# Hybrid attention and convolution block followed by a product-key expert layer

A Trainium2 kernel in Tile, and a series of changes to it. Each change is traced through the code, then its result is given.

After attention, convolution and the query projection, the top-k selection gives each token its experts among 16384. The first `TG` = 160 tokens fetch their experts by indirect DMA into "gt" tiles and accumulate in `gacc`. The other `TD` = 352 tokens run densely: `u_block` multiplies 128 experts at a time by `hd` and applies Gelu, `w_block` multiplies by the gates stored in `g_dram` and splits the product into a "W" tile, and `v_group` multiplies by the rows of `expert_v` in chunks of `CH` = 8 blocks. `split` stores a high part and a remainder in F32R, and `PASSES` names the three products that the tensor engine adds in PSUM. The first `RUN` blocks run before the chunk loop and park their Gelu results in "W" slots or in `gacc`; tracked dependencies between tile accesses order the engines, and a slot is released after the last access of its tile.

## The inputs

The reference program's inputs, by name, type and shape:

~~~text
x: float32 [1, 512, 2048]
c: float32 [1, 2048]
positions: int32 [1, 512]
w_ada: float32 [1, 2048, 12288]
b_ada: float32 [1, 12288]
norm1_g: float32 [1, 2048]
w_in: float32 [1, 2048, 6144]
conv_w: float32 [1, 3, 1024]
q_norm_g: float32 [1, 64]
k_norm_g: float32 [1, 64]
lambda_q1: float32 [1, 64]
lambda_k1: float32 [1, 64]
lambda_q2: float32 [1, 64]
lambda_k2: float32 [1, 64]
subln_g: float32 [1, 128]
w_out: float32 [1, 2048, 2048]
norm2_g: float32 [1, 2048]
w_peer_q: float32 [1, 2048, 2048]
sub_keys1: float32 [1, 128, 128]
sub_keys2: float32 [1, 128, 128]
expert_u: float32 [1, 16384, 2048]
expert_v: float32 [1, 16384, 2048]
~~~

## The kernel

This version passes the check below. Parts that the changes do not touch are left out, as marked.

~~~python
import math
from contextlib import ExitStack
import numpy as np
import concourse.bass as bass
import concourse.tile as tile
from concourse import mybir
from concourse.masks import make_identity
F32 = mybir.dt.float32
F32R = mybir.dt.float32r
BF16 = mybir.dt.bfloat16
I32 = mybir.dt.int32
U32 = mybir.dt.uint32
AF = mybir.ActivationFunctionType
OP = mybir.AluOpType
AX = mybir.AxisListType
PSUM = bass.MemoryType.PSUM
ORDER = mybir.DependencyInfo(mybir.DependencyClass.NoSync, mybir.DependencyReason.SCHED_ONLY)
SYNC = mybir.DependencyInfo(mybir.DependencyClass.Sync, mybir.DependencyReason.DATA)
P = 128
T = 512
D = 2048
KC = D // P
NT = T // P
NH = 8
NEXP = 16384
NK = 128
TOPK = 16
CONV = 1024
NORM_EPS = 1e-6
SUBLN_EPS = 1e-5
THETA = 10000.0
LAM_INIT = 0.8 - 0.6 * math.exp(0.0)
TG = 160
TD = T - TG
CH = 8
AHEAD = 2
GB = 32
GBUF = 4
PASSES = ((0, 0), (0, 1), (1, 0))
ADA_LATER = (0, 0, 1, 1, 1, 2, 2, 3, 3, 3, 0)
HEADS = (2, 2, 2, 2)
WO_ORDER = (0, 1, 2, 3, 4, 5, 8, 9, 10, 11, 12, 13, 14, 15, 6, 7)
UR_BUFS = 2
OG_MOD = 2
OG_ACT = 0
FINISH = ((), (0,), (1,), (2, 3))
RUN_MAX = 12
NW = CH + 2
NGE = 8
GE_BUFS = 1
OH_BUFS = (3, 2)
U_POOL = (0, 2)
UTF_BUFS = 2
POOL_G = 1
POOL_W = 1
POOL_V = 1
UT_BUFS = 5
VR_BUFS = 3
VS_BUFS = 4
STAGES = ((0, 2), (2, 2), (4, 4), (8, 4), (12, 4))
CAND = ((0, 1, 16), (1, 2, 8), (2, 4, 5), (4, 8, 3), (8, 16, 1))
NCAND = 54
def _two_pi_parts():
    rest, parts = 2.0 * math.pi, []
    for _ in range(3):
        e = math.floor(math.log2(rest)) - 7
        c = math.floor(rest / 2.0 ** e) * 2.0 ** e
        parts.append(c)
        rest -= c
    parts.append(float(np.float32(rest)))
    return parts
def hymba_peer(tc, x, c, positions, w_ada, b_ada, norm1_g, w_in, conv_w, q_norm_g, k_norm_g,
               lambda_q1, lambda_k1, lambda_q2, lambda_k2, subln_g, w_out, norm2_g,
# ... lines 74 to 76 left out
    w_ada, w_in, w_out, w_peer_q = w_ada[0], w_in[0], w_out[0], w_peer_q[0]
    expert_u, expert_v = expert_u[0], expert_v[0]
    def split(dst, src, eng=None):
        hi = nc.scalar.activation(dst[:, 0], src, AF.Copy)
        (eng or nc.vector).tensor_tensor(out=dst[:, 1], in0=src, in1=dst[:, 0].bitcast(F32), op=OP.subtract)
        return hi
    def rows(ap, n):
        return ap.rearrange("(r c) -> r c", r=n)
    def on_all(ap):
        return bass.AP(tensor=ap.tensor, offset=ap.offset, ap=[[0, P]] + list(ap.ap))
    with ExitStack() as ctx:
        const = ctx.enter_context(tc.tile_pool(name="const", bufs=1))
        y_dram = tc.dram_tile([KC, P, T], F32, name="y_dram")
        x1_dram = tc.dram_tile([KC, P, T], F32, name="x1_dram")
        g_dram = tc.dram_tile([TD // GB, NK, NK, GB], F32, name="g_dram")
        h_dram = tc.dram_tile([P, D], F32, name="h_dram")
        a_dram = tc.dram_tile([P, D], F32, name="a_dram")
        ident = const.tile([P, P], F32, name="ident")
        make_identity(nc, ident)
        modc = const.tile([P, 6, KC], F32, name="modc")
        big_ctx = ctx.enter_context(ExitStack())
        early = big_ctx.enter_context(tc.tile_pool(name="early", bufs=1))
        ones = early.tile([P, P], F32, name="ones")
        nc.vector.memset(ones, 1.0)
        eps1 = early.tile([P, 1], F32, name="eps1")
        nc.vector.memset(eps1, NORM_EPS)
        eps2 = early.tile([P, 1], F32, name="eps2")
        nc.vector.memset(eps2, SUBLN_EPS)
        vcol = early.tile([P, P], F32, name="vcol")
        ccol = early.tile([P, 48], F32, name="ccol")
        scol = early.tile([P, KC], F32, name="scol")
        a_col = early.tile([P, 2, KC], F32, name="a_col")
        gsub = early.tile([P, 1], F32, name="gsub")
        big = big_ctx.enter_context(tc.tile_pool(name="big", bufs=1))
        def big_tile(i):
            return big.tile([P, 2, T], F32R, name=f"big{i}")
        pre = ctx.enter_context(ExitStack())
        psX = pre.enter_context(tc.tile_pool(name="psX", bufs=2, space=PSUM))
        gw_ctx = ctx.enter_context(ExitStack())
        gw = gw_ctx.enter_context(tc.tile_pool(name="gw", bufs=2, side="right"))
        wp = pre.enter_context(tc.tile_pool(name="wp", bufs=2))
        def px():
            return psX.tile([P, T], F32, name="px")
        def pm():
            return psM.tile([P, T], F32, name="pm")
        xq_ctx = ExitStack()
        xqp = xq_ctx.enter_context(tc.tile_pool(name="xq", bufs=1, side="right"))
        xq = []
        for cq in range(4):
            xq.append(xqp.tile([P, NT, 512], F32, name=f"xq{cq}"))
            nc.sync.dma_start(xq[cq], x[:, cq * 512:(cq + 1) * 512].rearrange("(i p) d -> p i d", p=P))
        with tc.tile_pool(name="vec", bufs=1) as vec:
            vrow = vec.tile([P, P], F32, name="vrow")
# ... lines 130 to 132 left out
            crow = vec.tile([P, P], F32, name="crow")
# ... lines 134 to 136 left out
            pi_ = vec.tile([4, P], I32, name="pi_")
            nc.sync.dma_start(pi_, rows(positions[0], 4))
            pf_ = vec.tile([4, P], F32, name="pf_")
# ... lines 140 to 150 left out
        def ada(sec, k0, nk):
            n = nk * P
            kk = 1024 // n
            acc = gw.tile([P, n], F32, name="ada_acc")
            c0 = sec * D + k0 * P
            for kq in range(KC // kk):
                wt = gw.tile([P, kk, n], F32, name="ada_w", bufs=3)
                nc.sync.dma_start(wt, w_ada[kq * kk * P:(kq + 1) * kk * P, c0:c0 + n]
                                  .rearrange("(k p) n -> p k n", p=P))
                for k in range(kk):
                    s = scol[:, kq * kk + k:kq * kk + k + 1]
                    if kq == 0 and k == 0:
                        nc.vector.tensor_scalar(acc, wt[:, k], s, None, op0=OP.mult)
                    else:
                        nc.vector.scalar_tensor_tensor(acc, wt[:, k], s, acc, op0=OP.mult, op1=OP.add)
            t = px()
# ... lines 167 to 171 left out
        def gain_col(n, sec, k0, nk):
            s = slice(k0, k0 + nk)
            g0 = 96 + n * KC + k0
            nc.vector.scalar_tensor_tensor(a_col[:, n, s], modc[:, sec, s], 1.0, vcol[:, g0:g0 + nk],
                                           op0=OP.add, op1=OP.mult)
        later = [(sec, k0) for sec in (2, 3, 4, 5) for k0 in range(0, KC, 4)]
        def ada_later(n):
            for _ in range(n):
                if later:
                    sec, k0 = later.pop(0)
                    ada(sec, k0, 4)
                    if sec == 4:
                        gain_col(1, 4, k0, 4)
        def weights(w, r0, nk, c0, n):
            raw = wp.tile([P, nk, n], F32, name="wraw", bufs=4)
            nc.sync.dma_start(raw, w[r0:r0 + nk * P, c0:c0 + n].rearrange("(k p) n -> p k n", p=P))
            ws = wp.tile([P, 2, nk, n], F32R, name="wsp", bufs=3)
            weights.hi = split(ws, raw, nc.gpsimd)
            return ws
        hT = [None] * KC
        att = pre.enter_context(ExitStack())
        qk = att.enter_context(tc.tile_pool(name="qk", bufs=1))
        def qk_tile():
            return qk.tile([P, 4, T], F32, name="qk", bufs=5)
        def qkv_mm(banks, g, k0, last):
            ws = weights(w_in, k0 * P, 2, 3 * CONV + g * 512, 512)
            for k in range(2):
                kk = k0 + k
                for i in range(NT):
                    for n, (a, b) in enumerate(PASSES):
                        nc.tensor.matmul(banks[i], hT[kk][:, a, i * P:(i + 1) * P], ws[:, b, k],
                                         start=(kk == last[0] and n == 0), stop=(kk == last[1] and n == 2))
        ADA_N = list(ADA_LATER)
        raws = [qk_tile() for _ in range(4)]
        with xq_ctx, tc.tile_pool(name="psQ", bufs=6, space=PSUM) as psQ:
            ssx = xqp.tile([P, NT, 4], F32, name="ssx")
            rsx = xqp.tile([P, NT], F32, name="rsx")
# ... lines 209 to 214 left out
            def stage_h(k0, nk):
                cq = k0 // 4
                for k in range(k0, k0 + nk):
                    j = k % 4
                    t = px()
                    for i in range(NT):
                        nc.tensor.transpose(t[:, i * P:(i + 1) * P], xq[cq][:, i, j * P:(j + 1) * P], ident)
                    h = xqp.tile([P, T], F32, name="h", bufs=2)
                    nc.scalar.activation(h, t, AF.Identity, scale=a_col[:, 0, k:k + 1], bias=modc[:, 0, k:k + 1])
                    hT[k] = big_tile(k)
                    split(hT[k], h, nc.gpsimd)
            for sec in range(2):
                ada(sec, *STAGES[0])
            gain_col(0, 1, *STAGES[0])
            for cq in range(4):
                for i in range(NT):
                    nc.scalar.activation(xq[cq][:, i], xq[cq][:, i], AF.Copy, scale=rsx[:, i:i + 1])
                if cq == 0:
                    stage_h(*STAGES[0])
            for st, (k0, nk) in enumerate(STAGES):
                nxt = STAGES[st + 1] if st + 1 < len(STAGES) else None
                for g in range(4):
                    banks = [psQ.tile([P, T], F32, name="pqk") for _ in range(NT)]
                    for kq in range(nk // 2):
                        qkv_mm(banks, g, k0 + kq * 2, (k0, k0 + nk - 1))
                    for i in range(NT):
                        if k0 == 0:
# ... lines 242 to 251 left out
        psM = pre.enter_context(tc.tile_pool(name="psM", bufs=4, space=PSUM))
        psS = pre.enter_context(tc.tile_pool(name="psS", bufs=2, space=PSUM))
        va = att.enter_context(tc.tile_pool(name="va", bufs=1))
        qkt = att.enter_context(ExitStack())
        qt = qkt.enter_context(tc.tile_pool(name="qt", bufs=2))
        vv = va.tile([P, NT, CONV], F32, name="vv")
        tab = va.tile([P, 4, NT, 64], F32, name="tab")
        nlam = va.tile([P, 1], F32, name="nlam")
        identb = va.tile([P, P], BF16, name="identb")
        nc.vector.tensor_copy(identb, ident)
        maskb = va.tile([P, P], BF16, name="maskb")
        io = qt.tile([P, P], F32, name="io", bufs=1)
        nc.gpsimd.iota(io, pattern=[[1, P]], base=0, channel_multiplier=-1, allow_small_or_imprecise_dtypes=True)
        nc.vector.tensor_scalar(maskb, io, 0.0, -1e30, op0=OP.is_gt, op1=OP.mult)
        ang = qt.tile([P, 6, NT, 32], F32, name="ang", bufs=1)
# ... lines 267 to 283 left out
        gg = qt.tile([P, 2, 64], F32, name="gg", bufs=1)
# ... lines 285 to 288 left out
            def gb(lo):
                return gg[:, s, None, lo:lo + 32].to_broadcast([P, NT, 32])
# ... lines 291 to 294 left out
        lm = qt.tile([P, 4, 64], F32, name="lm", bufs=1)
# ... lines 296 to 298 left out
        le = qt.tile([P, 2], F32, name="le", bufs=1)
# ... lines 300 to 304 left out
        def turn(g):
            s = g // 2
            ss = qt.tile([P, NT, 8], F32, name="qss")
            for i in range(NT):
                sq = qt.tile([P, T], F32, name="qsq")
# ... lines 310 to 314 left out
            for i in range(NT):
                r = raws[g][:, i].rearrange("p (h d) -> p h d", d=64)
                nc.vector.tensor_tensor(out=r, in0=r, in1=ss[:, i, :, None].to_broadcast([P, 8, 64]), op=OP.mult)
                m = qt.tile([P, 8, 64], F32, name="qm")
                def tb(j, lo, n):
                    return tab[:, 2 * s + j, i, None, lo:lo + n].to_broadcast([P, 8, n])
# ... lines 321 to 339 left out
        at = att.enter_context(tc.tile_pool(name="at", bufs=2))
        probs = qk_tile()
        def head(h):
            osb = at.tile([P, NT, P], F32, name="osb")
            os_ = at.tile([P, 2, NT], F32, name="os_")
            for i in range(NT):
                w = (i + 1) * P
                pr, z = [], at.tile([P, 6], F32, name="z")
                for m in range(2):
                    sp = psS.tile([P, T], F32, name="sp")
# ... lines 350 to 365 left out
                aT = at.tile([P, T], F32, name="aT")
# ... lines 367 to 372 left out
                sq = at.tile([P, P], F32, name="osq")
# ... lines 374 to 380 left out
            yt = at.tile([P, T], F32, name="yt", bufs=1)
            nc.scalar.activation(yt, t, AF.Copy, scale=gsub)
            nc.sync.dma_start(y_dram[8 + h], yt)
        def conv(cp):
            got = []
            for g in (1, 2, 0):
# ... lines 387 to 395 left out
                for n2 in range(2):
                    if g == 1:
                        cc = at.tile([P, T], F32, name="cc")
# ... lines 399 to 402 left out
                    if g == 2:
                        z = at.tile([P, T + 2], F32, name="cz", bufs=1)
# ... lines 405 to 416 left out
        for cp in range(4):
# ... lines 418 to 420 left out
            if cp == 3:
                gw_ctx.close()
                xy_ctx = ExitStack()
                xy = xy_ctx.enter_context(tc.tile_pool(name="xy", bufs=2, side="right"))
# ... lines 425 to 429 left out
        x1p = wo.enter_context(tc.tile_pool(name="x1p", bufs=1))
        xw = wo.enter_context(tc.tile_pool(name="xw", bufs=2))
        yT = [None] * KC
        order = list(WO_ORDER)
        for k in order:
            yr = xy.tile([P, T], F32, name="yr", bufs=3)
# ... lines 436 to 439 left out
        sqs = x1p.tile([P, T], F32, name="sqs")
        for dg in range(4):
            xr = xy.tile([P, NT, 512], F32, name="xr")
# ... lines 443 to 453 left out
            for j in range(4):
# ... lines 455 to 458 left out
                xs = x1p.tile([P, T], F32, name=f"x1_{k}")
# ... lines 460 to 464 left out
                else:
                    sq = xw.tile([P, T], F32, name="xsq")
                    nc.scalar.activation(sq, xs, AF.Square)
                    nc.gpsimd.tensor_tensor(out=sqs, in0=sqs, in1=sq, op=OP.add)
                x1.append(xs)
        xy_ctx.close()
        t = px()
        nc.tensor.matmul(t, ones, sqs, start=True, stop=True)
        rst = x1p.tile([P, T], F32, name="rst")
        nc.scalar.activation(rst, t, AF.Sqrt, bias=eps1, scale=1.0 / D)
        nc.vector.reciprocal(rst, rst)
        ga = ctx.enter_context(tc.tile_pool(name="ga", bufs=1, side="right"))
        NG = 2 if TG > P else 1
        nb = TG - P
        fold = P // nb if nb else 0
        h2n = ga.tile([P, D], F32, name="h2n")
        h2T = [None] * KC
        for k in range(KC):
            xs = x1[k]
            nc.vector.scalar_tensor_tensor(xs, xs, a_col[:, 1, k:k + 1], rst, op0=OP.mult, op1=OP.mult)
            h2T[k] = big_tile(k)
            sh = modc[:, 3, k:k + 1]
            nc.scalar.activation(h2T[k][:, 0], xs, AF.Identity, bias=sh)
            nc.vector.scalar_tensor_tensor(h2T[k][:, 1], xs, sh, h2T[k][:, 0].bitcast(F32),
                                           op0=OP.add, op1=OP.subtract)
            hg = xw.tile([P, 2 * P], F32, name="hg")
            nc.scalar.activation(hg[:, :TG], xs[:, :TG], AF.Identity, bias=sh)
            for f in range(1, fold):
                nc.gpsimd.tensor_copy(hg[:, P + f * nb:P + (f + 1) * nb], hg[:, P:TG])
            t = px()
            for g in range(NG):
                nc.tensor.transpose(t[:, g * P:(g + 1) * P], hg[:, g * P:(g + 1) * P], ident)
            nc.scalar.activation(h2n[:, k * P:(k + 1) * P], t[:, 0:P], AF.Copy)
            if NG == 2:
                hb = xw.tile([P, P], F32, name="hb")
                nc.scalar.activation(hb, t[:, P:2 * P], AF.Copy)
                nc.sync.dma_start(h_dram[:, k * P:(k + 1) * P], hb)
        wo.close()
        res = ctx.enter_context(tc.tile_pool(name="res", bufs=1, side="right"))
        hd_p = ctx.enter_context(tc.tile_pool(name="hd_p", bufs=1, side="right"))
        op_ctx = ctx.enter_context(ExitStack())
        op_p = op_ctx.enter_context(tc.tile_pool(name="op_p", bufs=1, side="right"))
        tk_ctx = ctx.enter_context(ExitStack())
        tk = tk_ctx.enter_context(tc.tile_pool(name="tk", bufs=2, side="right"))
        keysT = tk.tile([P, 2, P], F32, name="keysT", bufs=1)
        for i, kk in enumerate((sub_keys1, sub_keys2)):
            kr = tk.tile([P, P], F32, name="kr", bufs=1)
# ... lines 512 to 515 left out
        iot = tk.tile([P, NCAND], F32, name="iot", bufs=1)
        nc.gpsimd.iota(iot, pattern=[[1, NCAND]], base=0, channel_multiplier=0, allow_small_or_imprecise_dtypes=True)
        idxf = [tk.tile([P, P], F32, name=f"idxf{i}", bufs=1) for i in range(NT)]
        gate = [(res if i < NG else tk).tile([P, P], F32, name=f"gate{i}", bufs=1) for i in range(NT)]
        hd = [hd_p.tile([P, 2, TD], F32R, name=f"hd{k}") for k in range(KC)]
        def dense_tokens(n, behind):
            k, r = divmod(n, 4)
            q, m = divmod(k, 4)
            t = nc.scalar.activation(hd[4 * m + r][q * 32:(q + 1) * 32],
                                     h2T[k][r * 32:(r + 1) * 32, :, TG:].bitcast(F32), AF.Copy)
            tc.add_manual_dep(t.ins, behind.ins.name, ORDER, reason="work left for the weights")
        def top16(v, ix, s, tmp):
            nc.vector.max(out=v[:, 0:8], in_=s)
            nc.vector.match_replace(out=tmp, in_to_replace=v[:, 0:8], in_values=s, imm_value=-3.0e38)
            nc.vector.max_index(out=ix[:, 0:8], in_max=v[:, 0:8], in_values=s)
            nc.vector.max(out=v[:, 8:16], in_=tmp)
            nc.vector.max_index(out=ix[:, 8:16], in_max=v[:, 8:16], in_values=tmp)
        def select(i, hp, s):
            v = tk.tile([P, 2, 2, 16], F32, name="tkv")
            ix = tk.tile([P, 2, 2, 16], U32, name="tki")
            for h in range(2):
                for m in range(2):
                    tmp = tk.tile([P, P], F32, name="tkt")
                    top16(v[:, h, m], ix[:, h, m], s[:, h, m], tmp)
            xf = tk.tile([P, 2, 2, 16], F32, name="tkf")
            nc.vector.tensor_scalar(xf[:, :, 0], ix[:, :, 0], float(NK), None, op0=OP.mult)
            nc.vector.tensor_copy(xf[:, :, 1], ix[:, :, 1])
            cv = tk.tile([P, 2, NCAND], F32, name="cv")
            ci = tk.tile([P, 2, NCAND], F32, name="ci")
            o = 0
            for (i0, i1, nj) in CAND:
                n = (i1 - i0) * nj
                for eng, dst, src in ((nc.vector, cv, v), (nc.gpsimd, ci, xf)):
                    eng.tensor_tensor(
                        out=dst[:, :, o:o + n].rearrange("p h (i j) -> p h i j", j=nj),
                        in0=src[:, :, 0, i0:i1, None].to_broadcast([P, 2, i1 - i0, nj]),
                        in1=src[:, :, 1, None, 0:nj].to_broadcast([P, 2, i1 - i0, nj]), op=OP.add)
                o += n
            for h in range(2):
                hh = hp * 2 + h
                px_ = tk.tile([P, 16], U32, name="tkp")
                pf = tk.tile([P, 16], F32, name="tkpf")
                tmp = tk.tile([P, NCAND], F32, name="tkt2")
                top16(gate[i][:, hh * 16:hh * 16 + 16], px_, cv[:, h], tmp)
                nc.vector.tensor_copy(pf, px_)
                eq = tk.tile([P, 16, NCAND], F32, name="tkj", bufs=1)
                nc.vector.tensor_tensor(out=eq, in0=iot[:, None, :].to_broadcast([P, 16, NCAND]),
                                        in1=pf[:, :, None].to_broadcast([P, 16, NCAND]), op=OP.is_equal)
                nc.gpsimd.tensor_tensor(out=eq, in0=eq, in1=ci[:, h, None, :].to_broadcast([P, 16, NCAND]), op=OP.mult)
                if hp == 3:
                    nc.gpsimd.tensor_tensor(out=eq[:, :, 0:NCAND // 2], in0=eq[:, :, 0:NCAND // 2],
                                            in1=eq[:, :, NCAND // 2:], op=OP.add)
                    eq = eq[:, :, 0:NCAND // 2]
                nc.vector.tensor_reduce(idxf[i][:, hh * 16:hh * 16 + 16], eq, axis=AX.X, op=OP.add)
        def scores(qs, i, sp, s):
            for j in range(4):
                nc.tensor.matmul(sp[:, j * P:(j + 1) * P], qs[j][:, i * P:(i + 1) * P], keysT[:, j % 2],
                                 start=True, stop=True)
            nc.scalar.activation(s, sp, AF.Copy)
            return s.rearrange("p (h m n) -> p h m n", h=2, m=2)
        for g in range(4):
            banks = [pm() for _ in range(4)]
            for kq in range(8):
                ws = weights(w_peer_q, kq * 256, 2, g * 512, 512)
                for n in range(2):
                    dense_tokens((g * 8 + kq) * 2 + n, weights.hi)
                for k in range(2):
                    kk = kq * 2 + k
                    for j in range(4):
                        for n, (a, b) in enumerate(PASSES):
                            nc.tensor.matmul(banks[j], ws[:, a, k, j * P:(j + 1) * P], h2T[kk][:, b],
                                             start=(kk == 0 and n == 0), stop=(kk == KC - 1 and n == 2))
            qs = []
            for j in range(4):
                q_ = tk.tile([P, T], F32, name=f"pq{j}", bufs=1)
                nc.scalar.activation(q_, banks[j], AF.Copy)
                qs.append(q_)
            if g:
                for i in range(NT):
                    select(i, g - 1, held[i])
            if g < 3:
                held = [scores(qs, i, psS.tile([P, T], F32, name="sp"), tk.tile([P, T], F32, name="tks", bufs=4))
# ... lines 598 to 600 left out
        if NG == 2:
            w = P // fold
            ib = res.tile([P, w], U32, name="ib")
            gb_ = res.tile([P, w], F32, name="gb_")
        def finish_select(i):
            gv = gate[i].rearrange("p (h k) -> p h k", k=16)
            mx = tk.tile([P, 8], F32, name="gmx")
# ... lines 608 to 613 left out
            idxu[i] = (res if i < NG else tk).tile([P, P], U32, name=f"idxu{i}", bufs=1)
            nc.vector.tensor_copy(idxu[i], idxf[i])
            if (i + 1) * P > TG:
                iu = tk.tile([P, 2, P], U32, name="iu")
                fi = tk.tile([P, 2, P], F32, name="fi")
# ... lines 619 to 621 left out
                t = psV.tile([P, 4, P], F32, name="pv")
# ... lines 623 to 625 left out
                opT[i] = op_p.tile([P, 3, P], F32, name=f"opT{i}")
                nc.scalar.activation(opT[i], t[:, 0:3], AF.Copy)
        pre.close()
        big_ctx.close()
        psA = ctx.enter_context(tc.tile_pool(name="psA", bufs=2, space=PSUM))
        psV = ctx.enter_context(tc.tile_pool(name="psV", bufs=6, space=PSUM))
        gp = ctx.enter_context(tc.tile_pool(name="gp", bufs=1))
        wpool = ctx.enter_context(tc.tile_pool(name="wpool", bufs=NW))
        up_ctx = ctx.enter_context(ExitStack())
        up = up_ctx.enter_context(tc.tile_pool(name="up", bufs=2))
        pace = []
        W, GE, G4 = {}, {}, {}
        UT, UR = {}, {}
        gacc = gp.tile([P, D], F32, name="gacc")
        RUN = min(NGE + D // TD, RUN_MAX)
        gts = {}
        def u_turn(n):
            e, q = divmod(n, 4)
            if e >= NK:
                return
            if q == 0:
                UR[0] = up.tile([P, 4, 512], F32, name="ur", bufs=UR_BUFS)
                for s in range(4):
                    nc.sync.dma_start(UR[0][s * 32:(s + 1) * 32],
                                      expert_u[e * P:(e + 1) * P, s * 512:(s + 1) * 512]
                                      .rearrange("(b r) d -> r b d", r=32))
            t = up.tile([P, 4, 4, 32], F32, name="utf", bufs=UTF_BUFS)
            o = q * P
            nc.vector.transpose(t, UR[0][:, :, o:o + P].rearrange("p b (c r) -> p c b r", r=32))
            UT[n] = up.tile([P, 2, 4, P], F32R, name="ut", bufs=UT_BUFS)
            split(UT[n], t.rearrange("p c b r -> p c (b r)"), nc.gpsimd if e < RUN and q in U_POOL else nc.vector)
        def u_block(e, behind=None):
            pa = psA.tile([P, T], F32, name="pa")
            for q in range(4):
                u_turn(e * 4 + q + AHEAD)
                ut = UT.pop(e * 4 + q)
                for j in range(4):
                    k = q * 4 + j
                    for n, (a, b) in enumerate(PASSES):
                        mm = nc.tensor.matmul(pa[:, :TD], ut[:, a, j], hd[k][:, b],
                                              start=(k == 0 and n == 0), stop=(k == KC - 1 and n == 2))
                        if behind is not None:
                            tc.add_manual_dep(mm.ins, behind.ins.name, ORDER, reason="work left for the turn")
                            behind = None
                if e >= RUN:
                    pace.append(mm)
                    gather_to(e // CH * CH + (e % CH + (q + 1) / 4) * 0.55)
            if e < NGE:
                if e % 2 == 0:
                    gts[0] = wpool.tile([P, 2, TD], F32, name="W")
                GE[e] = gts[0][:, e % 2]
            elif e < RUN:
                GE[e] = gacc[:, (e - NGE) * TD:(e - NGE + 1) * TD]
            else:
                GE[e] = up.tile([P, TD], F32, name="ge", bufs=GE_BUFS)
            nc.scalar.activation(GE[e], pa[:, :TD], AF.Gelu)
        held = [scores(qs, i, psV.tile([P, T], F32, name="pv"), gp.tile([P, D // 2], F32, name="gt", bufs=GBUF)[:, 0:T])
                for i in range(NT)]
        for n in range(AHEAD):
            u_turn(n)
        def w_block(e):
            if e % 4 == 0:
                G4[0] = up.tile([P, TD // GB, 4, GB], F32, name="g4", bufs=1)
                nc.sync.dma_start(G4[0], g_dram[:, :, e:e + 4, :].rearrange("b p i t -> p b i t"))
            ge = GE.pop(e)
            g_ = ge.rearrange("p (b t) -> p b t", t=GB)
            (nc.gpsimd if POOL_G else nc.vector).tensor_tensor(out=g_, in0=g_, in1=G4[0][:, :, e % 4, :], op=OP.mult)
            W[e] = wpool.tile([P, 2, TD], F32R, name="W")
            split(W[e], ge, nc.gpsimd if POOL_W else nc.vector)
        for i in range(NT):
            u_block(i)
# ... lines 697 to 700 left out
        if NG == 2:
            gidx.append(ib)
            ggate.append(gb_)
        ga_a = gp.tile([P, 2, P], F32, name="ga_a")
        def gathered(src, g, j, f):
            t = gp.tile([P, D // 2], F32, name="gt", bufs=GBUF)
            d = nc.gpsimd.indirect_dma_start(out=t, out_offset=None, in_=src,
                                             in_offset=bass.IndirectOffsetOnAxis(ap=gidx[g][:, j:j + 1], axis=0),
                                             element_offset=f * (D // 2))
            if pace:
                tc.add_manual_dep(d.ins, pace[-1].ins.name, SYNC, reason="pace of the gathers")
            return t
        def gather_u(g, j, f):
            t = gathered(expert_u, g, j, f)
            nc.vector.scalar_tensor_tensor(t, t, 1.0, h2n[:, f * D // 2:(f + 1) * D // 2], op0=OP.mult, op1=OP.mult,
                                           accum_out=ga_a[:, f, j:j + 1])
        def gather_w(g, w):
            a = ga_a[:, 0, :w]
            nc.vector.tensor_tensor(out=a, in0=a, in1=ga_a[:, 1, :w], op=OP.add)
            nc.scalar.activation(a, a, AF.Gelu)
            nc.vector.tensor_tensor(out=a, in0=a, in1=ggate[g], op=OP.mult)
        def gather_v(g, j, f):
            t = gathered(expert_v, g, j, f)
            a = ga_a[:, 0, j:j + 1]
            s = slice(f * D // 2, (f + 1) * D // 2)
            if j == 0:
                nc.vector.tensor_scalar(gacc[:, s], t, a, None, op0=OP.mult)
            else:
                nc.vector.scalar_tensor_tensor(gacc[:, s], t, a, gacc[:, s], op0=OP.mult, op1=OP.add)
        def gather_next():
            nc.sync.dma_start(a_dram, gacc)
            nc.sync.dma_start(h2n, h_dram)
            w = P // fold
            for f in range(fold):
                nc.sync.dma_start(ib[f * nb:(f + 1) * nb, :], idxu[1][0:nb, f * w:(f + 1) * w])
                nc.sync.dma_start(gb_[f * nb:(f + 1) * nb, :], gate[1][0:nb, f * w:(f + 1) * w])
        steps = []
        for g in range(NG):
            w = P if g == 0 else P // fold
            if g:
                steps.append((gather_next, ()))
            steps += [(gather_u, (g, j, f)) for j in range(w) for f in range(2)] + [(gather_w, (g, w))] + \
                     [(gather_v, (g, j, f)) for j in range(w) for f in range(2)]
        done = [0]
        def gather_to(blocks):
            first = 0.55 * CH
            frac = min(1.0, max(0.0, (blocks - first) / (NK - first - CH)))
            while done[0] < math.ceil(len(steps) * frac):
                f, a = steps[done[0]]
                f(*a)
                done[0] += 1
        with tc.tile_pool(name="gs", bufs=2, side="right") as gs:
            iof = gs.tile([P, P], F32, name="iof", bufs=1)
            nc.gpsimd.iota(iof, pattern=[[1, P]], base=0, channel_multiplier=0, allow_small_or_imprecise_dtypes=True)
            nb_ = TD // GB
            for b in range(nb_):
                gt_ = gs.tile([P, NK, GB], F32, name="gtile")
                for t4 in range(0, GB, 4):
                    i, tt = divmod(TG + b * GB + t4, P)
                    o = opT[i]
                    oh = gs.tile([P, 2, 4, P], F32, name="oh", bufs=OH_BUFS[0])
                    nc.vector.tensor_tensor(out=oh, in0=iof[:, None, None, :].to_broadcast([P, 2, 4, P]),
                                            in1=o[:, 0:2, tt:tt + 4, None].to_broadcast([P, 2, 4, P]), op=OP.is_equal)
                    og = gs.tile([P, 4, P], F32, name="og", bufs=OH_BUFS[1])
                    if (b * GB + t4) // 4 % OG_MOD < OG_ACT:
                        for j in range(4):
                            nc.scalar.activation(og[:, j], oh[:, 0, j], AF.Copy, scale=o[:, 2, tt + j:tt + j + 1])
                    else:
                        nc.gpsimd.tensor_tensor(out=og, in0=oh[:, 0],
                                                in1=o[:, 2, tt:tt + 4, None].to_broadcast([P, 4, P]), op=OP.mult)
                    pg = psV.tile([P, 4, P], F32, name="pv")
                    for j in range(4):
                        gm = nc.tensor.matmul(pg[:, j], oh[:, 1, j], og[:, j], start=True, stop=True)
                    nc.scalar.activation(gt_[:, :, t4:t4 + 4], pg.rearrange("p t n -> p n t"), AF.Copy)
                nc.sync.dma_start(g_dram[b], gt_)
                if b >= nb_ - (RUN - NT):
                    u_block(RUN - nb_ + b, behind=gm if b == nb_ - 1 else None)
        op_ctx.close()
        vp = ctx.enter_context(tc.tile_pool(name="vp", bufs=2, side="right"))
        acc = vp.tile([P, KC, TD], F32, name="acc", bufs=1)
        def v_group(ch, dg):
            pv = [psV.tile([P, T], F32, name="pv") for _ in range(4)]
            for b2 in range(CH // 2):
                e0 = ch * CH + b2 * 2
                vr = vp.tile([P, 2, 512], F32, name="vr", bufs=VR_BUFS)
                nc.sync.dma_start(vr, expert_v[e0 * P:(e0 + 2) * P, dg * 512:(dg + 1) * 512]
                                  .rearrange("(b p) d -> p b d", p=P))
                vs = []
                for bb in range(2):
                    vs.append(vp.tile([P, 2, 512], F32R, name="vs", bufs=VS_BUFS))
                    split(vs[bb], vr[:, bb], nc.gpsimd if (b2 * 2 + bb) % 4 < POOL_V else nc.vector)
                for j in range(4):
                    for bb in range(2):
                        b = b2 * 2 + bb
                        for n, (a, m) in enumerate(PASSES):
                            mm = nc.tensor.matmul(pv[j][:, :TD], vs[bb][:, a, j * P:(j + 1) * P], W[e0 + bb][:, m],
                                                  start=(b == 0 and n == 0), stop=(b == CH - 1 and n == 2))
                pace.append(mm)
                gather_to(ch * CH + CH * 0.55 + (dg * (CH // 2) + b2 + 1) * 0.225)
            for j in range(4):
                k = dg * 4 + j
                if ch == 0:
                    nc.vector.tensor_copy(acc[:, k], pv[j][:, :TD])
                else:
                    nc.vector.tensor_tensor(out=acc[:, k], in0=acc[:, k], in1=pv[j][:, :TD], op=OP.add)
        def finish(dg):
            xs = fin.tile([P, 4, T], F32, name="xs", bufs=1)
            nc.sync.dma_start(xs, x1_dram[dg * 4:(dg + 1) * 4].rearrange("k p t -> p k t"))
            if NG == 2:
                ar = fin.tile([P, 512], F32, name="ar")
                nc.sync.dma_start(ar, a_dram[:, dg * 512:(dg + 1) * 512])
            else:
                ar = gacc[:, dg * 512:(dg + 1) * 512]
            for j in range(4):
                k = dg * 4 + j
                pt = psA.tile([P, T], F32, name="pa").rearrange("p (j t) -> p j t", t=P)
                nc.tensor.transpose(pt[:, 0], ar[:, j * P:(j + 1) * P], ident)
                ft = fin.tile([P, TG], F32, name="ft")
                nc.scalar.activation(ft[:, 0:P], pt[:, 0], AF.Copy)
                if NG == 2:
                    nc.tensor.transpose(pt[:, 1], gacc[:, k * P:(k + 1) * P], ident)
                    nc.scalar.activation(ft[:, P:], pt[:, 1, 0:nb], AF.Copy)
                    for f in range(1, fold):
                        nc.vector.tensor_tensor(out=ft[:, P:], in0=ft[:, P:],
                                                in1=pt[:, 1, f * nb:(f + 1) * nb], op=OP.add)
                g2 = modc[:, 5, k:k + 1]
                nc.vector.scalar_tensor_tensor(xs[:, j, 0:TG], ft, g2, xs[:, j, 0:TG], op0=OP.mult, op1=OP.add)
                nc.vector.scalar_tensor_tensor(xs[:, j, TG:], acc[:, k], g2, xs[:, j, TG:],
                                               op0=OP.mult, op1=OP.add)
            for i in range(NT):
                po = psV.tile([P, T], F32, name="pv")
                for j in range(4):
                    nc.tensor.transpose(po[:, j * P:(j + 1) * P], xs[:, j, i * P:(i + 1) * P], ident)
                ot = fin.tile([P, T], F32, name="ot")
                nc.scalar.activation(ot, po, AF.Copy)
                nc.sync.dma_start(out[i * P:(i + 1) * P, dg * 512:(dg + 1) * 512], ot)
        nch = NK // CH
        fin = None
        for ch in range(nch):
            for b in range(CH):
                e = ch * CH + b
                if e >= RUN:
                    u_block(e)
                w_block(e)
            if ch == nch - 1:
                up_ctx.close()
                fin = ctx.enter_context(tc.tile_pool(name="fin", bufs=2))
# ... lines 848 to 853 left out
_INS = ["x", "c", "positions", "w_ada", "b_ada", "norm1_g", "w_in", "conv_w", "q_norm_g", "k_norm_g",
        "lambda_q1", "lambda_k1", "lambda_q2", "lambda_k2", "subln_g", "w_out", "norm2_g",
        "w_peer_q", "sub_keys1", "sub_keys2", "expert_u", "expert_v"]
_OUTS = [((1, T, D), "float32")]
def kernel(**inputs):
# ... lines 859 to 862 left out
    for name in _INS:
        a = np.ascontiguousarray(inputs[name])
        arrays[f"in_{name}_dram"] = a
        args.append(nc.dram_tensor(f"in_{name}_dram", a.shape, mybir.dt.from_np(a.dtype), kind="ExternalInput").ap())
    for i, (shape, dtype) in enumerate(_OUTS):
        dt = mybir.dt.from_np(np.dtype(dtype))
        args.append(nc.dram_tensor(f"out_{i}_dram", shape, dt, kind="ExternalOutput").ap())
# ... lines 870 to 874 left out
~~~

## The check

Each version is built for the chip and then run in the instruction-level simulator with its race detector on. The run must end, and the outputs must be finite and agree with the reference within bounds. A version can fail by a data race (a PSUM bank conflict among them), a semaphore race, a deadlock, NaN or inf, wrong values, a read of memory that it has not written, or a refusal by the build. The simulator fills memory that was never written with NaN and refuses most reads of bytes that still belong to an earlier tile. Tile gives a tile its slot at its first write; tiles of one tag take their slots in the order in which the code first writes them, while other ready work may be reordered; a deadlock over slots is found when the kernel is built.

## Change 1, to the kernel above

~~~diff
--- before.py
+++ after.py
@@ -670,14 +670,11 @@
                 if e >= RUN:
                     pace.append(mm)
                     gather_to(e // CH * CH + (e % CH + (q + 1) / 4) * 0.55)
-            if e < NGE:
-                if e % 2 == 0:
-                    gts[0] = wpool.tile([P, 2, TD], F32, name="W")
-                GE[e] = gts[0][:, e % 2]
-            elif e < RUN:
-                GE[e] = gacc[:, (e - NGE) * TD:(e - NGE + 1) * TD]
+            if NW <= e < RUN:
+                GE[e] = gacc[:, (e - NW) * TD:(e - NW + 1) * TD]
             else:
-                GE[e] = up.tile([P, TD], F32, name="ge", bufs=GE_BUFS)
+                W[e] = wpool.tile([P, 2, TD], F32R, name="W")
+                GE[e] = W[e][:, 1].bitcast(F32)
             nc.scalar.activation(GE[e], pa[:, :TD], AF.Gelu)
         held = [scores(qs, i, psV.tile([P, T], F32, name="pv"), gp.tile([P, D // 2], F32, name="gt", bufs=GBUF)[:, 0:T])
                 for i in range(NT)]
~~~

The change makes `u_block` store its Gelu result in the second half of a `W[e]` tile it allocates from `wpool`, except blocks from `NW` up to `RUN`, which use `gacc`. Two things are to be checked: whether each `gacc` slice is read by `w_block` before `gather_v` overwrites it, and whether a "W" slot can come free for every tile that `u_block` and `w_block` first write.

`RUN` is min(8 + 5, 12) = 12 and `NW` is 10, so only blocks 10 and 11 use `gacc`, in columns 0 to 703. `w_block(10)` and `w_block(11)` belong to `ch` = 1. `steps` has 643 entries; its first `gather_v` is entry 257, which `gather_to` reaches once `blocks` passes 50.6, in `ch` = 6. The reads come first in the code, and the tracked dependency keeps the overwrite behind them.

Blocks 0 to 9 each first write a "W" tile with their Gelu: ten tiles against `bufs=NW` = 10. `w_block` still executes `W[e] = wpool.tile([P, 2, TD], F32R, name="W")`, so `w_block(0)` asks for an eleventh slot, first written by the `AF.Copy` in `split`.

Block 0's old tile is last read by the `OP.subtract` of that same `split`, which also reads `dst[:, 0]` of the eleventh tile. The subtraction waits for the copy, the copy for a slot, and the slot for the subtraction. Blocks 1 to 9 need new tiles that come later in the tag's order, and `v_group` reads only new tiles. All ten slots stay held, and the build deadlocks.

Verdict: it deadlocks.

Result: the version deadlocked.

~~~text
DeadlockException: Deadlock detected!
Tile W_11441 (needed by I-11442, InstActivation from kernel.py::80) is waiting for a slot of tag 'W' (without tag= or offset=, a tile's tag is its name) of pool 'wpool' (bufs=10); all of that tag's slots are held by W_10326, W_10484, W_10642, W_10800, W_10958, W_11116, W_9342, W_9496, W_9661, W_9826.
Tile vs_11559 (needed by I-11560, InstActivation from kernel.py::80) is waiting for a slot of tag 'vs' (without tag= or offset=, a tile's tag is its name) of pool 'vp' (bufs=4); all of that tag's slots are held by vs_11480, vs_11483, vs_11522, vs_11525.
Tile vr_11681 (needed by I-11682, InstDMACopy from kernel.py::783) is waiting for a slot of tag 'vr' (without tag= or offset=, a tile's tag is its name) of pool 'vp' (bufs=3); all of that tag's slots are held by vr_11557, vr_11594, vr_11644.
[cut]
~~~

## Change 2, to the kernel above

~~~diff
--- before.py
+++ after.py
@@ -44,10 +44,8 @@
 OG_MOD = 2
 OG_ACT = 0
 FINISH = ((), (0,), (1,), (2, 3))
-RUN_MAX = 12
+RUN_MAX = 15
 NW = CH + 2
-NGE = 8
-GE_BUFS = 1
 OH_BUFS = (3, 2)
 U_POOL = (0, 2)
 UTF_BUFS = 2
@@ -77,9 +75,8 @@
     w_ada, w_in, w_out, w_peer_q = w_ada[0], w_in[0], w_out[0], w_peer_q[0]
     expert_u, expert_v = expert_u[0], expert_v[0]
     def split(dst, src, eng=None):
-        hi = nc.scalar.activation(dst[:, 0], src, AF.Copy)
+        nc.scalar.activation(dst[:, 0], src, AF.Copy)
         (eng or nc.vector).tensor_tensor(out=dst[:, 1], in0=src, in1=dst[:, 0].bitcast(F32), op=OP.subtract)
-        return hi
     def rows(ap, n):
         return ap.rearrange("(r c) -> r c", r=n)
     def on_all(ap):
@@ -186,7 +183,7 @@
             raw = wp.tile([P, nk, n], F32, name="wraw", bufs=4)
             nc.sync.dma_start(raw, w[r0:r0 + nk * P, c0:c0 + n].rearrange("(k p) n -> p k n", p=P))
             ws = wp.tile([P, 2, nk, n], F32R, name="wsp", bufs=3)
-            weights.hi = split(ws, raw, nc.gpsimd)
+            split(ws, raw, nc.gpsimd)
             return ws
         hT = [None] * KC
         att = pre.enter_context(ExitStack())
@@ -518,12 +515,11 @@
         idxf = [tk.tile([P, P], F32, name=f"idxf{i}", bufs=1) for i in range(NT)]
         gate = [(res if i < NG else tk).tile([P, P], F32, name=f"gate{i}", bufs=1) for i in range(NT)]
         hd = [hd_p.tile([P, 2, TD], F32R, name=f"hd{k}") for k in range(KC)]
-        def dense_tokens(n, behind):
-            k, r = divmod(n, 4)
+        def dense_tokens(k):
             q, m = divmod(k, 4)
-            t = nc.scalar.activation(hd[4 * m + r][q * 32:(q + 1) * 32],
-                                     h2T[k][r * 32:(r + 1) * 32, :, TG:].bitcast(F32), AF.Copy)
-            tc.add_manual_dep(t.ins, behind.ins.name, ORDER, reason="work left for the weights")
+            for r in range(4):
+                nc.sync.dma_start(hd[4 * m + r][q * 32:(q + 1) * 32].bitcast(F32),
+                                  h2T[k][r * 32:(r + 1) * 32, :, TG:].bitcast(F32))
         def top16(v, ix, s, tmp):
             nc.vector.max(out=v[:, 0:8], in_=s)
             nc.vector.match_replace(out=tmp, in_to_replace=v[:, 0:8], in_values=s, imm_value=-3.0e38)
@@ -577,14 +573,14 @@
             banks = [pm() for _ in range(4)]
             for kq in range(8):
                 ws = weights(w_peer_q, kq * 256, 2, g * 512, 512)
-                for n in range(2):
-                    dense_tokens((g * 8 + kq) * 2 + n, weights.hi)
                 for k in range(2):
                     kk = kq * 2 + k
                     for j in range(4):
                         for n, (a, b) in enumerate(PASSES):
                             nc.tensor.matmul(banks[j], ws[:, a, k, j * P:(j + 1) * P], h2T[kk][:, b],
                                              start=(kk == 0 and n == 0), stop=(kk == KC - 1 and n == 2))
+            for k in range(4 * g, 4 * g + 4):
+                dense_tokens(k)
             qs = []
             for j in range(4):
                 q_ = tk.tile([P, T], F32, name=f"pq{j}", bufs=1)
@@ -637,8 +633,7 @@
         W, GE, G4 = {}, {}, {}
         UT, UR = {}, {}
         gacc = gp.tile([P, D], F32, name="gacc")
-        RUN = min(NGE + D // TD, RUN_MAX)
-        gts = {}
+        RUN = min(NW + D // TD, RUN_MAX)
         def u_turn(n):
             e, q = divmod(n, 4)
             if e >= NK:
@@ -670,14 +665,11 @@
                 if e >= RUN:
                     pace.append(mm)
                     gather_to(e // CH * CH + (e % CH + (q + 1) / 4) * 0.55)
-            if e < NGE:
-                if e % 2 == 0:
-                    gts[0] = wpool.tile([P, 2, TD], F32, name="W")
-                GE[e] = gts[0][:, e % 2]
-            elif e < RUN:
-                GE[e] = gacc[:, (e - NGE) * TD:(e - NGE + 1) * TD]
+            if NW <= e < RUN:
+                GE[e] = gacc[:, (e - NW) * TD:(e - NW + 1) * TD]
             else:
-                GE[e] = up.tile([P, TD], F32, name="ge", bufs=GE_BUFS)
+                W[e] = wpool.tile([P, 2, TD], F32R, name="W")
+                GE[e] = W[e][:, 1].bitcast(F32)
             nc.scalar.activation(GE[e], pa[:, :TD], AF.Gelu)
         held = [scores(qs, i, psV.tile([P, T], F32, name="pv"), gp.tile([P, D // 2], F32, name="gt", bufs=GBUF)[:, 0:T])
                 for i in range(NT)]
~~~

The change fills `hd` by DMA after each group's matmuls, raises `RUN` to 15, and puts Gelu results in per-block `W[e]` tiles or `gacc`. Two things are to be checked: whether `hd`, written through an F32 bitcast, holds the values and format that `u_block`'s F32R matmuls need, and whether `wpool` can supply every "W" tile that `u_block` and `w_block` first write.

`h2T[k][:, 0]` is written by an `activation` and `h2T[k][:, 1]` by a vector subtraction, both into an F32R tile. `dense_tokens(k)` moves pieces of 32 partitions with F32 views on both sides, so nothing is cast; the Trainium skill's DMA page ties a casting DMA to GpSimd and lets a plain one go from the sync queue. With `k` from 0 to 15 and `r` from 0 to 3, 64 pieces fill four quadrants of sixteen `hd` tiles, and tracked dependencies put the matmuls behind them. `hd` carries the right bits.

`RUN` is min(10 + 5, 15) = 15. Blocks 10 to 14 take five `gacc` slices, 1760 of 2048 columns. Blocks 0 to 9 each first write a "W" tile, which fills all `NW` = 10 slots before the chunk loop.

`w_block(0)` then allocates another "W" tile, the eleventh, first written by the `AF.Copy` in `split`. Block 0's old tile is released only after the `OP.subtract` there, which reads the eleventh tile's `dst[:, 0]`. Blocks 1 to 9 release theirs only in later `w_block` calls, whose own new tiles queue behind the eleventh. Copy, slot and subtraction wait in a circle: deadlock.

Verdict: it deadlocks.

Result: the version deadlocked.

~~~text
DeadlockException: Deadlock detected!
Tile W_11666 (needed by I-11667, InstActivation from kernel.py::78) is waiting for a slot of tag 'W' (without tag= or offset=, a tile's tag is its name) of pool 'wpool' (bufs=10); all of that tag's slots are held by W_10080, W_10238, W_10396, W_10554, W_10712, W_10870, W_9342, W_9496, W_9661, W_9826.
Tile vs_11784 (needed by I-11785, InstActivation from kernel.py::78) is waiting for a slot of tag 'vs' (without tag= or offset=, a tile's tag is its name) of pool 'vp' (bufs=4); all of that tag's slots are held by vs_11705, vs_11708, vs_11747, vs_11750.
Tile vr_11906 (needed by I-11907, InstDMACopy from kernel.py::778) is waiting for a slot of tag 'vr' (without tag= or offset=, a tile's tag is its name) of pool 'vp' (bufs=3); all of that tag's slots are held by vr_11782, vr_11819, vr_11869.
[cut]
~~~

## Change 3, to the kernel above

~~~diff
--- before.py
+++ after.py
@@ -44,9 +44,9 @@
 OG_MOD = 2
 OG_ACT = 0
 FINISH = ((), (0,), (1,), (2, 3))
-RUN_MAX = 12
+RUN_MAX = 15
 NW = CH + 2
-NGE = 8
+NGE = 10
 GE_BUFS = 1
 OH_BUFS = (3, 2)
 U_POOL = (0, 2)
@@ -77,9 +77,8 @@
     w_ada, w_in, w_out, w_peer_q = w_ada[0], w_in[0], w_out[0], w_peer_q[0]
     expert_u, expert_v = expert_u[0], expert_v[0]
     def split(dst, src, eng=None):
-        hi = nc.scalar.activation(dst[:, 0], src, AF.Copy)
+        nc.scalar.activation(dst[:, 0], src, AF.Copy)
         (eng or nc.vector).tensor_tensor(out=dst[:, 1], in0=src, in1=dst[:, 0].bitcast(F32), op=OP.subtract)
-        return hi
     def rows(ap, n):
         return ap.rearrange("(r c) -> r c", r=n)
     def on_all(ap):
@@ -186,7 +185,7 @@
             raw = wp.tile([P, nk, n], F32, name="wraw", bufs=4)
             nc.sync.dma_start(raw, w[r0:r0 + nk * P, c0:c0 + n].rearrange("(k p) n -> p k n", p=P))
             ws = wp.tile([P, 2, nk, n], F32R, name="wsp", bufs=3)
-            weights.hi = split(ws, raw, nc.gpsimd)
+            split(ws, raw, nc.gpsimd)
             return ws
         hT = [None] * KC
         att = pre.enter_context(ExitStack())
@@ -518,12 +517,11 @@
         idxf = [tk.tile([P, P], F32, name=f"idxf{i}", bufs=1) for i in range(NT)]
         gate = [(res if i < NG else tk).tile([P, P], F32, name=f"gate{i}", bufs=1) for i in range(NT)]
         hd = [hd_p.tile([P, 2, TD], F32R, name=f"hd{k}") for k in range(KC)]
-        def dense_tokens(n, behind):
-            k, r = divmod(n, 4)
+        def dense_tokens(k):
             q, m = divmod(k, 4)
-            t = nc.scalar.activation(hd[4 * m + r][q * 32:(q + 1) * 32],
+            for r in range(4):
+                nc.scalar.activation(hd[4 * m + r][q * 32:(q + 1) * 32],
                                      h2T[k][r * 32:(r + 1) * 32, :, TG:].bitcast(F32), AF.Copy)
-            tc.add_manual_dep(t.ins, behind.ins.name, ORDER, reason="work left for the weights")
         def top16(v, ix, s, tmp):
             nc.vector.max(out=v[:, 0:8], in_=s)
             nc.vector.match_replace(out=tmp, in_to_replace=v[:, 0:8], in_values=s, imm_value=-3.0e38)
@@ -577,14 +575,14 @@
             banks = [pm() for _ in range(4)]
             for kq in range(8):
                 ws = weights(w_peer_q, kq * 256, 2, g * 512, 512)
-                for n in range(2):
-                    dense_tokens((g * 8 + kq) * 2 + n, weights.hi)
                 for k in range(2):
                     kk = kq * 2 + k
                     for j in range(4):
                         for n, (a, b) in enumerate(PASSES):
                             nc.tensor.matmul(banks[j], ws[:, a, k, j * P:(j + 1) * P], h2T[kk][:, b],
                                              start=(kk == 0 and n == 0), stop=(kk == KC - 1 and n == 2))
+            for k in range(4 * g, 4 * g + 4):
+                dense_tokens(k)
             qs = []
             for j in range(4):
                 q_ = tk.tile([P, T], F32, name=f"pq{j}", bufs=1)
~~~

The change raises `NGE` to 10 and `RUN_MAX` to 15, and issues the `dense_tokens` copies after each group's matmuls without the manual ordering edge. Two things are to be checked: whether the "W" slots shared by paired Gelu tiles and `W[e]` come free in the order `w_block` needs them, and whether the five `gacc` slices fit and are read before `gather_v` writes there.

Blocks 0 to 9 pair up in five "W" tiles, and pair p is last read by `w_block(2p + 1)`. `w_block(e)` adds one tile, so in `ch` = 0 the slots in use are e + 1 new tiles plus 5 - e // 2 pairs: 6, 7, 7, 8, 8, 9, 9, 10 for e = 0 to 7, against `NW` = 10. Nine remain after block 7, and `w_block(8)` takes the tenth. `w_block(9)` waits for one of `W[0]` to `W[7]`, whose readers, the matmuls of `v_group` with `ch` = 0, use no "W" tile of a block after 7. No circle forms.

`RUN` is min(10 + 5, 15) = 15, so blocks 10 to 14 use `gacc` up to column 5 × 352 = 1760 of 2048. Their `w_block` calls are in `ch` = 1. The first `gather_v` is entry 257 of 643 in `steps`, due once `blocks` passes 50.6, in `ch` = 6, and the tracked dependency holds it behind the reads.

The dropped `ORDER` edge was NoSync. The copies with `k` from 0 to 15 and `r` from 0 to 3 still fill every quadrant of sixteen `hd` tiles, and the matmuls in `u_block` still follow those writes.

Verdict: it passes the check.

Result: the version passed the check.

## Change 4, on top of change 3

~~~diff
--- before.py
+++ after.py
@@ -668,14 +668,11 @@
                 if e >= RUN:
                     pace.append(mm)
                     gather_to(e // CH * CH + (e % CH + (q + 1) / 4) * 0.55)
-            if e < NGE:
-                if e % 2 == 0:
-                    gts[0] = wpool.tile([P, 2, TD], F32, name="W")
-                GE[e] = gts[0][:, e % 2]
-            elif e < RUN:
-                GE[e] = gacc[:, (e - NGE) * TD:(e - NGE + 1) * TD]
+            if NW <= e < RUN:
+                GE[e] = gacc[:, (e - NW) * TD:(e - NW + 1) * TD]
             else:
-                GE[e] = up.tile([P, TD], F32, name="ge", bufs=GE_BUFS)
+                W[e] = wpool.tile([P, 2, TD], F32R, name="W")
+                GE[e] = W[e][:, 1].bitcast(F32)
             nc.scalar.activation(GE[e], pa[:, :TD], AF.Gelu)
         held = [scores(qs, i, psV.tile([P, T], F32, name="pv"), gp.tile([P, D // 2], F32, name="gt", bufs=GBUF)[:, 0:T])
                 for i in range(NT)]
~~~

The change replaces the paired Gelu tiles and the `ge` tile with the second half of a `W[e]` tile allocated in `u_block`, keeping `gacc` for blocks from `NW` to `RUN`. Two things are to be checked: whether every "W" tile first written in `u_block` or `w_block` can obtain a `wpool` slot, and whether `w_block` reads each Gelu result intact through the bitcast view `GE[e]`.

`NW` is 10 and `RUN` is 15, as in the version it starts from. Blocks 0 to 3 run before the loop over `nb_` = 11 token groups, and blocks 4 to 14 run inside it. Blocks 0 to 9 each first write their own "W" tile with the Gelu, and blocks 10 to 14 use `gacc`. Ten tiles therefore fill `bufs=NW` = 10 before the chunk loop starts.

`w_block(0)` multiplies in place in the old tile, then rebinds `W[e] = wpool.tile([P, 2, TD], F32R, name="W")`. This eleventh tile is first written by the `AF.Copy` in `split` and needs a slot. Block 0's old tile leaves only after the `OP.subtract` of that `split`, which reads the eleventh tile's `dst[:, 0]` and so waits for the copy. Blocks 1 to 9 leave in later `w_block` calls, whose new tiles follow the eleventh in the tag's order.

The view itself is sound: `GE[e]` is written and read as F32 on the same bytes, and the rebinding leaves it on the old tile. With ten slots held and none releasable, the build deadlocks in the first `split` of `w_block`.

Verdict: it deadlocks.

Result: the version deadlocked.

~~~text
DeadlockException: Deadlock detected!
Tile W_11666 (needed by I-11667, InstActivation from kernel.py::80) is waiting for a slot of tag 'W' (without tag= or offset=, a tile's tag is its name) of pool 'wpool' (bufs=10); all of that tag's slots are held by W_10080, W_10238, W_10396, W_10554, W_10712, W_10870, W_9342, W_9496, W_9661, W_9826.
Tile vs_11784 (needed by I-11785, InstActivation from kernel.py::80) is waiting for a slot of tag 'vs' (without tag= or offset=, a tile's tag is its name) of pool 'vp' (bufs=4); all of that tag's slots are held by vs_11705, vs_11708, vs_11747, vs_11750.
Tile vr_11906 (needed by I-11907, InstDMACopy from kernel.py::781) is waiting for a slot of tag 'vr' (without tag= or offset=, a tile's tag is its name) of pool 'vp' (bufs=3); all of that tag's slots are held by vr_11782, vr_11819, vr_11869.
[cut]
~~~
